# A change to a kernel

A Trainium2 kernel in Tile. Each change is traced through the code before it is run; then its result is given, and at the end why.

## The inputs

From the reference program:

~~~python
D_MODEL = 1024
BATCH = 1
SEQ = 1024
DEPTH = 1
GRID_W = 64
N_MEM = 256
HEAD_DIM = 64
NA_HEADS = 6
NA_WIDTH = NA_HEADS * HEAD_DIM
NA_WIN_ROWS = 8
NA_WIN_COLS = 16
RW_HEADS = 6
RW_WIDTH = RW_HEADS * HEAD_DIM
DECAY_LORA = 64
AAA_LORA = 64
GATE_LORA = 128
MEM_HEADS = 4
MEM_WIDTH = MEM_HEADS * HEAD_DIM
N_BRANCH = 3
N_EXPERTS = 16
EC_CAPACITY = 2
EXPERT_FF = 2 * D_MODEL
RMS_EPS = 1e-6
GN_EPS = 64e-5
IN_WIDTHS = (NA_WIDTH, NA_WIDTH, NA_WIDTH, RW_WIDTH, RW_WIDTH, RW_WIDTH, DECAY_LORA, AAA_LORA, GATE_LORA, MEM_WIDTH, D_MODEL, D_MODEL, D_MODEL)
D_IN = sum(IN_WIDTHS)
kernel_name = 'hybrid_na_rwkv7_mem_ecmoe_encoder'
~~~

The reference program's inputs, by name, type and shape:

~~~text
x: float32 [1, 1024, 1024]
mem: float32 [1, 256, 1024]
norm_mix_g: float32 [1, 1024]
norm_mem_g: float32 [1, 1024]
w_in: float32 [1, 1024, 5888]
na_rpb: float32 [1, 6, 15, 31]
rw_mu_rkv: float32 [1, 2, 3, 384]
rw_mu_w: float32 [1, 2, 64]
rw_mu_a: float32 [1, 2, 64]
rw_w0: float32 [1, 2, 384]
rw_w2: float32 [1, 2, 64, 384]
rw_a0: float32 [1, 2, 384]
rw_a2: float32 [1, 2, 64, 384]
rw_k_k: float32 [1, 384]
rw_k_a: float32 [1, 384]
rw_r_k: float32 [1, 6, 64]
rw_g2: float32 [1, 128, 384]
rw_ln_g: float32 [1, 384]
rw_ln_b: float32 [1, 384]
w_mem_kv: float32 [1, 1024, 512]
w_branch_na: float32 [1, 384, 1024]
w_branch_rw: float32 [1, 384, 1024]
w_branch_mem: float32 [1, 256, 1024]
w_out: float32 [1, 1024, 1024]
norm_ffn_g: float32 [1, 1024]
w_router: float32 [1, 1024, 16]
w_exp_gate: float32 [1, 16, 1024, 2048]
w_exp_up: float32 [1, 16, 1024, 2048]
w_exp_down: float32 [1, 16, 2048, 1024]
norm_final_g: float32 [1024]
~~~

## The kernel

This version passes the check below. Parts that the changes do not touch are left out, as marked.

~~~python
import math
from contextlib import ExitStack
import numpy as np
import concourse.bass as bass
import concourse.tile as tile
from concourse import mybir
from concourse._compat import with_exitstack
import concourse._compat as _compat
def _warn_once_fixed(msg, *args, **kwargs):
    kwargs.pop("level", None)
_compat.warn_once_per_call_stack = _warn_once_fixed
_compat.log.warn_once_per_call_stack = _warn_once_fixed
# ... lines 13 to 19 left out
I32 = mybir.dt.int32
U32 = mybir.dt.uint32
AF = mybir.ActivationFunctionType
OP = mybir.AluOpType
AX = mybir.AxisListType
PSUM = bass.MemoryType.PSUM
DRAM = bass.MemoryType.DRAM
S = 1024
D = 1024
NM = 256
NE = 16
CAP = 128
FF = 2048
KD = 8
NCH = 2
NT = NCH * 64
NSTEP = S // NT
NB = 12 * NCH
CEXP = math.exp(-0.5)
NEG = -1.0e30
RAWB, SPLB = 14, 4
DGE = 8192
# ... lines 42 to 52 stand in the diff
def shape_constants():
    p = np.arange(128)
    f = np.arange(128)
    ph, fh = p // 64, f // 64
    pt, ft = p % 64, f % 64
    same = ph[:, None] == fh[None, :]
    c = {}
    c["ident"] = (p[:, None] == f[None, :])
    c["cent"] = (p[:, None] == f[None, :]) - same / 64.0
    c["ones128"] = same
    t = np.arange(64)
    strict = t[None, :] > pt[:, None]
    incl = t[None, :] >= pt[:, None]
    c["mscore"] = np.concatenate([strict, incl], 1)
    own = ph[:, None, None] == np.arange(2)[None, :, None]
    c["ownin"] = (own & incl[:, None]).reshape(128, 128)
    c["hsel"] = ph[:, None] == np.arange(2)[None, :]
    e = np.zeros((128, 8, 32))
    for i in range(4):
        for q in range(8):
            e[NB * i:NB * i + NB, q, 4 * q + i] = 1.0
    c["eye32"] = e.reshape(128, 256)
    cols, at = [], {}
    n = 0
    for k_, v in c.items():
        v = np.asarray(v, np.float32)
        at[k_] = (n, n + v.shape[1])
        n += v.shape[1]
        cols.append(v)
    return np.ascontiguousarray(np.concatenate(cols, 1)), at
_CARR, _CAT = shape_constants()
_SCAN = np.ones((128, S // 64, 65), np.float32)
_SCAN[:, :, 0] = 0.0
NL = S // 64 * 65
_PAR = {}
def lay(inputs):
    a = {k: np.asarray(v) for k, v in inputs.items()}
    cm = lambda v: np.ascontiguousarray(v.reshape(-1, v.shape[-1] // 128, 128).transpose(2, 0, 1).reshape(128, -1))
    o = {}
    o["x"] = a["x"][0]
    o["mem"] = a["mem"][0]
    w = a["w_in"][0]
    cut = np.cumsum([0, 384, 384, 384, 384, 384, 384, 64, 64, 128, 256, 1024, 1024, 1024])
    s = lambda i: w[:, cut[i]:cut[i + 1]]
    wt = np.concatenate([s(6), s(7), s(8), s(3), s(4), s(5), s(0), s(1), s(2), s(9), s(10), s(11), s(12)], 1)
    tiles = lambda m: np.ascontiguousarray(m.reshape(m.shape[0] // 128, 128, m.shape[1] // 128, 128).transpose(2, 1, 0, 3))
    o["wt"] = tiles(wt)
# ... lines 100 to 106 stand in the diff
           ("rk", cm(a["rw_r_k"].reshape(1, 384))), ("lng", cm(a["rw_ln_g"])), ("lnb", cm(a["rw_ln_b"])),
           ("gffn", cm(a["norm_ffn_g"]))]
    n = 0
    for k, v in par:
        _PAR[k] = (n, n + v.shape[1])
        n += v.shape[1]
    o["par"] = np.ascontiguousarray(np.concatenate([v for _, v in par], 1))
    o["lora"] = np.ascontiguousarray(np.concatenate([a["rw_w2"][0], a["rw_a2"][0]], 1).transpose(1, 0, 2))
    o["g2"] = a["rw_g2"][0]
    o["gmix"], o["gmem"], o["gffn"], o["gfin"] = a["norm_mix_g"], a["norm_mem_g"], a["norm_ffn_g"], a["norm_final_g"][None]
    o["wr"] = np.ascontiguousarray(a["w_router"][0].reshape(8, 128, 16).transpose(1, 0, 2))
    for n, m in (("wg", "w_exp_gate"), ("wu", "w_exp_up")):
        o[n] = a[m][0].reshape(NE, 2, 4, 128, 4, 512).transpose(0, 4, 1, 3, 2, 5)
# ... lines 120 to 135 stand in the diff
    ir = np.clip(kr[None] - r[:, None] + 7, 0, 14)
    ic = np.clip(kc[None] - c[:, None] + 15, 0, 30)
# ... lines 138 to 144 stand in the diff
    dbg = dbg or {}
    V, A, G, PE, SP = nc.vector, nc.scalar, nc.gpsimd, nc.tensor, nc.sync
    LO, UP = slice(0, 64), slice(64, 128)
    dram = ctx.enter_context(tc.tile_pool(name="dram", bufs=1, space=DRAM))
    def scratch(name, shape):
        if name in dbg:
            return dbg[name]
        t = dram.tile(list(shape), F32, name=name)
        return t
    cp = ctx.enter_context(tc.tile_pool(name="cp", bufs=1))
    cst = cp.tile([128, _CARR.shape[1]], F32, name="cst")
    par = cp.tile([128, T["par"].shape[1]], F32, name="par")
    def C(n):
        return cst[:, _CAT[n][0]:_CAT[n][1]]
    def P_(n, i):
        return par[:, _PAR[n][0] + i:_PAR[n][0] + i + 1]
    ident = C("ident")
    mhalf = cp.tile([128, 16], F32, name="mhalf")
    V.memset(mhalf, -0.5)
    def row_b(name, pool):
        t = pool.tile([128, D], F32, name="grow")
        src = T[name]
        A.dma_start(t, bass.AP(tensor=src.tensor, offset=src.offset, ap=[[0, 128], [1, D]]))
        return t
    pz = [scratch(f"pz{d}", (15, 128, S)) for d in range(2)]
    pl = [scratch(f"pl{d}", (3, 128, NL)) for d in range(2)]
    plat = scratch("plat", (1, 128, S))
    pna = scratch("pna", (9, 128, S))
    pmq = scratch("pmq", (2, 128, S))
    pgt = scratch("pgt", (24, 128, S))
    pkv = scratch("pkv", (4, 128, NM))
    bon = [scratch(f"bon{d}", (3, 128, S)) for d in range(2)]
    yrw = [scratch(f"yrw{d}", (3, 128, S)) for d in range(2)]
    acc = scratch("acc", (S, D))
    h2d = scratch("h2d", (S, D))
    def rinv_of(ss, dst, n, inv_n, eps):
        t = cp.tile([128, 16], F32, name="rinv_t", bufs=2)
        V.tensor_scalar(t[:, :n], ss, inv_n, eps, op0=OP.mult, op1=OP.add)
        G.tensor_tensor(dst, t[:, :n], mhalf[:, :n], op=OP.pow)
    def newton(y, x, t):
        V.tensor_scalar(y.bitcast(I32), x.bitcast(I32), 1, None, op0=OP.logical_shift_right)
        V.tensor_scalar(y.bitcast(I32), y.bitcast(I32), -1, 0x5f3759df, op0=OP.mult, op1=OP.add)
        for _ in range(3):
            V.tensor_mul(t, y, y)
            V.scalar_tensor_tensor(t, t, -0.5, x, op0=OP.mult, op1=OP.mult)
            V.scalar_tensor_tensor(y, t, 1.5, y, op0=OP.add, op1=OP.mult)
    def split(pool, raw, shape, name, bufs, eng=None):
        hi = pool.tile(shape, F32R, name=name + "h", bufs=bufs)
        lo = pool.tile(shape, F32R, name=name + "l", bufs=bufs)
        split_to(hi, lo, raw, eng)
        return hi, lo
    def split_to(hi, lo, src, eng=None):
        if eng:
            eng.tensor_copy(hi, src)
        else:
            A.activation(hi, src, AF.Copy)
        V.tensor_sub(lo, src, hi.bitcast(F32))
    def mm3(out_, k_, K, lh, ll, rh, rl):
        PE.matmul(out_, lh, rh, start=(k_ == 0), stop=False)
        PE.matmul(out_, ll, rh, start=False, stop=False)
        PE.matmul(out_, lh, rl, start=False, stop=(k_ == K - 1))
# ... lines 206 to 211 left out
    def norm_T(pool, tps, src, ntile, grow, hi, lo):
        for i in range(ntile):
            with tc.high_priority(PRI):
                xt = pool.tile([128, D], F32, name="xt", bufs=XTB)
                SP.dma_start(xt, src[i * 128:(i + 1) * 128, :])
            sq = pool.tile([128, D], F32, name="sq", bufs=1)
            ss = pool.tile([128, 2], F32, name="ss", bufs=2)
            A.activation(sq, xt, AF.Square, accum_out=ss[:, 0:1])
# ... lines 220 to 222 left out
            for b in range(2):
                p = tps.tile([128, 512], F32, name="tr", bufs=5)
                for k in range(4):
                    PE.transpose(p[:, k * 128:(k + 1) * 128], h[:, (4 * b + k) * 128:(4 * b + k + 1) * 128], ident)
                split_to(hi[:, 4 * b:4 * b + 4, i * 128:(i + 1) * 128], lo[:, 4 * b:4 * b + 4, i * 128:(i + 1) * 128],
                         p.rearrange("p (k t) -> p k t", k=4))
    def project(rawp, w, j0, j1, rh, rl, n, func, scale, dst):
        for j in range(j0, j1):
            with tc.high_priority(100):
                raw = rawp.tile([128, KD, 128], F32, name="wraw", bufs=3)
                SP.dma_start(raw, w[j])
                wh, wl = split(pp, raw, [128, KD, 128], "w", 2)
            for s0 in range(0, n, 512):
                m = min(512, n)
                p = pbank()
                for k in range(KD):
                    mm3(p[:, :m], k, KD, wh[:, k], wl[:, k], rh[:, k, s0:s0 + m], rl[:, k, s0:s0 + m])
                with tc.high_priority():
                    po = pp.tile([128, 512], F32, name="po", bufs=2)
                    A.activation(po[:, :m], p[:, :m], func, scale=scale)
                SP.dma_start(dst[j - j0][:, s0:s0 + m], po[:, :m])
    hhi = pp.tile([128, KD, S], F32R, name="hhi")
    hlo = pp.tile([128, KD, S], F32R, name="hlo")
    with tc.tile_pool(name="wp", bufs=1, side="right", reuse_waits="tile") as wp:
        with (tc.tile_pool(name="np", bufs=1, side="right", reuse_waits="tile") as npool,
              tc.tile_pool(name="tps", bufs=1, space=PSUM, reuse_waits="tile") as tps):
            mhi = npool.tile([128, KD, NM], F32R, name="mhi")
            mlo = npool.tile([128, KD, NM], F32R, name="mlo")
            gm = npool.tile([128, D], F32, name="gm")
            gx = npool.tile([128, D], F32, name="gx")
            for t, nm in ((gm, "gmem"), (gx, "gmix")):
                A.dma_start(t, bass.AP(tensor=T[nm].tensor, offset=T[nm].offset, ap=[[0, 128], [1, D]]))
                if nm == "gmem":
                    A.dma_start(cst, T["cst"])
                    A.dma_start(par, T["par"])
            norm_T(npool, tps, T["mem"], 2, gm, mhi, mlo)
            norm_T(npool, tps, T["x"], 8, gx, hhi, hlo)
            project(wp, T["wkv"], 0, 4, mhi, mlo, NM, AF.Copy, 1.0, pkv)
        with (tc.tile_pool(name="qp", bufs=1, side="right", reuse_waits="tile") as qp,
              tc.tile_pool(name="qps", bufs=1, space=PSUM, reuse_waits="tile") as qps):
# ... lines 263 to 267 left out
            V.tensor_scalar(hka[:, 3:6], kas, -0.5, 1.0, op0=OP.mult, op1=OP.add)
            omu = qp.tile([128, 18], F32, name="omu")
            V.tensor_scalar(omu, par[:, _PAR["mu"][0]:_PAR["mu"][1]], -1.0, 1.0, op0=OP.mult, op1=OP.add)
            omw = qp.tile([128, 2], F32, name="omw")
            V.tensor_scalar(omw, par[:, _PAR["muwa"][0]:_PAR["muwa"][1]], -1.0, 1.0, op0=OP.mult, op1=OP.add)
# ... lines 273 to 275 left out
            for j in range(3):
                V.tensor_scalar(bork[:, j], C("ones128"), P_("rk", j), None, op0=OP.mult)
            lora = qp.tile([128, 2, 384], F32, name="lora")
            A.dma_start(lora, T["lora"])
            scan = qp.tile([128, NL], F32, name="scan")
            A.dma_start(scan, T["scan"])
# ... lines 282 to 284 left out
            def row(n, name, bufs):
                with tc.high_priority():
                    raw = wp.tile([128, KD, 128], F32, name="wraw", bufs=3)
                    SP.dma_start(raw, T["wt"][n])
                    wh, wl = split(pp, raw, [128, KD, 128], "w", 2)
                pf = qp.tile([128, S + 2], F32, name=name, bufs=bufs)
                G.memset(pf[:, 0:S + 2:S + 1], 0.0)
                for s0 in (0, 512):
                    p = pbank()
                    for k in range(KD):
                        mm3(p, k, KD, wh[:, k], wl[:, k], hhi[:, k, s0:s0 + 512], hlo[:, k, s0:s0 + 512])
                    with tc.high_priority():
                        A.activation(pf[:, 1 + s0:513 + s0], p, AF.Copy)
# ... lines 298 to 318 left out
            for j in range(3):
# ... lines 320 to 332 left out
                for d in range(2):
# ... lines 334 to 340 left out
                    rb = qp.tile([128, 8, 2, 64], F32, name="rb", bufs=1)
# ... lines 342 to 379 left out
    rp = rctx.enter_context(tc.tile_pool(name="rp", bufs=1, side="right", reuse_waits="tile"))
# ... lines 381 to 383 left out
        return rps.tile([128, 3, 128], F32, name="tr", bufs=2)
# ... lines 385 to 388 left out
    V.tensor_scalar(nsel, C("hsel"), -1.0, None, op0=OP.mult)
# ... lines 390 to 411 left out
    def load_unit(u):
# ... lines 413 to 416 left out
        pt = rp.tile([128, 12, NT], F32, name="pt", bufs=2)
        SP.dma_start(pt, pz[d][0:12, :, t0:t0 + NT].rearrange("j p t -> p j t"))
        XV = rp.tile([128, 3, NCH, 64], F32, name="XV", bufs=NU + 1)
# ... lines 420 to 423 left out
    def prep(u):
        ld, pt, XV = raw_in.pop(u)
# ... lines 426 to 439 left out
                V.scalar_tensor_tensor(fl(AR[:, :, :, 1, h]), fl(ch(R)), C("hsel")[:, h:h + 1], fl(E[:, :, :, 1:65]), op0=OP.mult, op1=OP.mult)
# ... lines 441 to 510 left out
    def chain(u):
# ... lines 512 to 519 left out
        def keys(c):
            pt = one()
# ... lines 522 to 530 left out
            A.activation(g[UP, :, :, 0, :], pv[UP, :, None, 0:64].to_broadcast([64, 3, 2, 64]), AF.Copy)
            A.activation(g[LO, :, :, 1, :], pv[LO, :, None, 0:64].to_broadcast([64, 3, 2, 64]), AF.Copy)
            bks[c] = bk
        def decay(c):
            sp = rp.tile([128, 3, 64], F32, name="sp", bufs=2)
            for h, q in enumerate((LO, UP)):
                V.tensor_mul(sp[q], gs[c][q, :, 0, h, :], pc[q, :, c].to_broadcast([64, 3, 64]))
            return sp
        keys(0)
        for h in range(2):
            q = slice(64 * h, 64 * h + 32)
            A.activation(LoT[q, :, :, h, 32:64], LT[q, :, :, 32:64], AF.Copy)
        yield
        for c in range(NCH):
            g = gs[c]
            gn = newG()
            gs.append(gn)
            u0 = chb()
            for j in range(3):
                for h, q in enumerate((LO, UP)):
                    PE.matmul(u0[q, j], AR[:, j, c, 0, h, :], g[:, j, 0, h, :], start=True, stop=True)
            u0s = rp.tile([128, 3, 64], F32, name="u0s", bufs=2)
            A.activation(u0s, u0, AF.Copy)
            sp = decay(c)
            yield
            u1 = chb()
            tb = lambda j: Tb[:, c, j].rearrange("p h t -> p (h t)")
            for j in range(3):
                PE.matmul(u1[:, j], tb(j), u0s[:, j], start=(j == 0), stop=False, skip_group_check=True)
            u1s = rp.tile([128, 3, 64], F32, name="u0s", bufs=2)
            A.activation(u1s, u1, AF.Copy)
            yield
            w = chb()
            for j in range(3):
                PE.matmul(w[:, j], LoT[:, c, j].rearrange("p h t -> p (h t)"), u1s[:, j], start=True, stop=True)
            ws = rp.tile([128, 3, 64], F32, name="u0s", bufs=2)
            A.activation(ws, w, AF.Copy)
            yield
            for j in range(3):
                PE.matmul(u1[:, j], tb(j), ws[:, j], start=False, stop=(j == 2), skip_group_check=True)
            V.tensor_copy(g[LO, :, 1, 0, :], u1[LO])
            A.activation(g[UP, :, 1, 1, :], u1[UP], AF.Copy)
            if c + 1 < NCH:
                keys(c + 1)
            yield
            sn = chb()
            for j in range(3):
                for h, q in enumerate((LO, UP)):
                    PE.matmul(sn[q, j], bks[c][:, j, 64 * h:64 * h + 64], g[:, j, 1, h, :], start=True, stop=True)
            for j in range(3):
                for h, q in enumerate((LO, UP)):
                    V.scalar_tensor_tensor(gn[q, j, 0, h, :], sn[q, j], pc[q, j, c], sp[q, j], op0=OP.mult, op1=OP.add)
            y = chb()
            for j in range(3):
                for h, q in enumerate((LO, UP)):
                    PE.matmul(y[q, j], g[:, j, 0, h, :], AR[:, j, c, 1, h, :], start=(j == 0), stop=False, skip_group_check=True)
            for j in range(3):
                for h, q in enumerate((LO, UP)):
                    PE.matmul(y[q, j], g[:, j, 1, h, :], LBs[c][:, j, h, :], start=False, stop=(j == 2), skip_group_check=True)
            if d == 0:
                dst = ysb[:, :, c * 64:c * 64 + 64]
            else:
                e = NT - 1 - c * 64
                dst = ysb[:, :, e:(e - 64 if e >= 64 else None):-1]
            A.activation(dst, y, AF.Copy)
            yield
        Gst[d] = gs[NCH]
        SP.dma_start(yrw[d][:, :, ta:ta + NT].rearrange("j p t -> p j t"), ysb)
        yield
    def fill_gen():
        jobs = []
        for j0, j1, fn, sc_, dst in ((11, 14, AF.Copy, 0.125, pna[0:3]), (14, 20, AF.Copy, 1.0, pna[3:9]),
                                     (20, 22, AF.Copy, 0.125, pmq), (22, 46, AF.Tanh, 0.5, pgt)):
            jobs += [(j, fn, sc_, dst[j - j0]) for j in range(j0, j1)]
        jobs = jobs[:NFILL]
        raws, ops = {}, {}
        def load(n):
            if n < len(jobs):
                raws[n] = pp.tile([128, KD, 128], F32, name="wraw", bufs=1)
                SP.dma_start(raws[n], T["wt"][jobs[n][0]])
        def prepw(n):
            if n < len(jobs):
                ops[n] = split(pp, raws.pop(n), [128, KD, 128], "w", 2)
        pend = []
        def evac():
            while pend:
                p, n, s0 = pend.pop()
                _, fn, sc_, dst = jobs[n]
                po = pp.tile([128, 512], F32, name="po", bufs=2)
                A.activation(po, p, fn, scale=sc_)
                SP.dma_start(dst[:, s0:s0 + 512], po)
# ... lines 622 to 624 left out
        for n in range(len(jobs)):
            wh, wl = ops.pop(n)
            for s0 in (0, 512):
                p = pbank()
                for k in range(KD):
                    for i, (l, r) in enumerate(((wh, hhi), (wl, hhi), (wh, hlo))):
                        PE.matmul(p, l[:, k], r[:, k, s0:s0 + 512], start=(k == 0 and i == 0), stop=(k == KD - 1 and i == 2))
# ... lines 632 to 636 left out
                        yield
                pend.append((p, n, s0))
        evac()
        while True:
            yield
# ... lines 642 to 644 left out
    with tc.manual_schedule():
        fill = fill_gen()
        tail = 0
        next(fill)
        load_unit(0)
        for _ in range(PRE):
            next(fill)
        rows = done = PRE
        for k in range(-2, len(units)):
            gens = []
            if k >= 0:
                gens.append(chain(k))
            if 0 <= k + 1 < len(units):
                gens.append(t_inverse(k + 1))
            if k + 2 < len(units):
                gens.append(prep(k + 2))
            while gens:
                gens = [g for g in gens if next(g, 0) is None]
                rows += (ROW0 if k < 0 else PER_ROW) if k < len(units) - 2 else (NFILL * 48 - RES - tail) / 28
                tail = done if k < len(units) - 2 else tail
                while done < rows:
                    next(fill)
                    done += 1
        for _ in range(NFILL * 48 + 1 - done):
            next(fill)
    rctx.close()
    rps_ctx.close()
    pre_ctx.close()
    pctx.close()
    yctx = ExitStack()
    aps_ctx = ExitStack()
    aps = aps_ctx.enter_context(tc.tile_pool(name="aps", bufs=1, space=PSUM, reuse_waits="tile"))
    ap = yctx.enter_context(tc.tile_pool(name="ap_", bufs=1, side="right", reuse_waits="tile"))
    mqx = ExitStack()
    mp = mqx.enter_context(tc.tile_pool(name="mq", bufs=1, reuse_waits="tile"))
    yh = mp.tile([128, KD, S], F32R, name="yh")
    yl = mp.tile([128, KD, S], F32R, name="yl")
# ... lines 682 to 688 stand in the diff
        lg = gq.tile([128, S], F32, name="lg")
        SP.dma_start(lg, plat[0])
        its = [(t0, j) for t0 in (0, 512) for j in range(3)]
        ld = {}
        def load(n):
            if n < len(its):
                t0, j = its[n]
                ld[n] = []
                for nm, src in (("y0", yrw[0]), ("y1", yrw[1]), ("b0", bon[0]), ("b1", bon[1])):
                    t = gq.tile([128, 512], F32, name=nm, bufs=2)
                    SP.dma_start(t, src[j][:, t0:t0 + 512])
                    ld[n].append(t)
        load(0)
        yield
        for n, (t0, j) in enumerate(its):
            load(n + 1)
            y0, y1, b0, b1 = ld.pop(n)
            G.tensor_tensor(y0, y0, y1, op=OP.add)
            G.tensor_tensor(b0, b0, b1, op=OP.add)
            if n == 0:
                A.activation(lg, lg, AF.Tanh, scale=0.5)
                G.tensor_scalar(lg, lg, 0.5, 0.5, op0=OP.mult, op1=OP.add)
            yield
            yield
            pcb = abank("gn")
            PE.matmul(pcb, C("cent"), y0, start=True, stop=True)
            A.activation(y1, pcb, AF.Copy)
            A.activation(b1, pcb, AF.Square)
            yield
            pn = abank("gn")
            for i in range(4):
                PE.matmul(pn[:, 2 * i:2 * i + 2], b1[:, i * 128:(i + 1) * 128], C("hsel"), start=True, stop=True)
            rn = gq.tile([128, 8], F32, name="grn", bufs=2)
            rinv_of(pn[:, 0:8], rn, 8, 1.0 / 64, 64e-5)
            rb = gq.tile([128, 8, 64], F32, name="grb", bufs=1)
            yield
            yield
            A.activation(rb, rn[:, :, None].to_broadcast([128, 8, 64]), AF.Copy)
            yield
            pb = abank("gn")
            for i in range(4):
                PE.transpose(pb[:, i * 128:(i + 1) * 128], rb[:, 2 * i:2 * i + 2].rearrange("p h t -> p (h t)"), ident)
            V.tensor_mul(y1, y1, pb)
            yield
            A.activation(y1, y1, AF.Identity, bias=P_("lnb", j), scale=P_("lng", j))
            G.tensor_tensor(y1, y1, b0, op=OP.add)
            pg = abank("gn")
            PE.matmul(pg, g2[:, j * 128:(j + 1) * 128], lg[:, t0:t0 + 512], start=True, stop=True)
            yield
            V.tensor_mul(y1, pg, y1)
            yield
# ... lines 740 to 895 stand in the diff
                f, a, b = items[n]
                live[n] = f(a, b)
# ... lines 898 to 906 stand in the diff
                pass
        gqx.close()
    aps_ctx.close()
    yctx.close()
    wbp = mqx.enter_context(tc.tile_pool(name="wbp", bufs=1, reuse_waits="tile"))
    def wbr(dt_):
        with tc.high_priority():
            raw = wbp.tile([128, KD, 128], F32, name="wraw", bufs=2)
            SP.dma_start(raw, T["wbr"][dt_])
            if dt_ >= WB0:
                return split(wbp, raw, [128, KD, 128], "w", 2)
        w = [wbp.tile([128, KD, 128], F32R, name=f"w{v}", bufs=2) for v in "hl"]
        for k in range(0, KD, WBK):
            split_to(*(v[:, k:k + WBK] for v in w), raw[:, k:k + WBK])
        return w
    mctx = ExitStack()
    mps = mctx.enter_context(tc.tile_pool(name="mps", bufs=1, space=PSUM, reuse_waits="tile"))
    rawp = ctx.enter_context(tc.tile_pool(name="rawp", bufs=1, side="right", reuse_waits="tile"))
    wo0 = [[rawp.tile([128, 4, 512], F32R, name=f"raw{2 * v + b}") for b in range(2)] for v in range(2)]
    gs = [[[rawp.tile([128, 4, 512], F32R, name=f"raw{4 + 4 * t + 2 * v + b}") for b in range(2)] for v in range(2)]
          for t in range(2)]
    def mbank(tag="acc", bufs=4):
        return mps.tile([128, 512], F32, name=tag, bufs=bufs)
    def wout_half(n, stage, hs, k0=0, k1=KD):
        for k in range(k0, k1, 2):
            raw = stage.tile([128, KD, 128], F32, name="wraw", bufs=2).rearrange("p (k j) c -> p k (j c)", k=2)
            SP.dma_start(raw, T["wout"][n][:, k:k + 2])
            split_to(*(h[k // 4][:, k % 4:k % 4 + 2] for h in hs), raw)
        return hs
    with tc.tile_pool(name="mt", bufs=1, side="right", reuse_waits="tile") as mt:
        wq = [None, None]
        for dt_ in range(KD):
            wh, wl = wbr(dt_)
            for t0 in range(0, S, 512):
                gt = mt.tile([128, 3, 512], F32, name="gt", bufs=2)
                with tc.high_priority():
                    SP.dma_start(gt, pgt.rearrange("(b d) p t -> d p b t", b=3)[dt_][:, :, t0:t0 + 512])
                m = mt.tile([128, 512], F32, name="m", bufs=1)
                for b, (k0, n) in enumerate(((0, 3), (6, 2), (3, 3))):
                    gb = (0, 2, 1)[b]
                    p = mbank()
                    for k in range(n):
                        mm3(p, k, n, wh[:, k0 + k], wl[:, k0 + k], yh[:, k0 + k, t0:t0 + 512], yl[:, k0 + k, t0:t0 + 512])
                    if b == 0:
                        V.scalar_tensor_tensor(m, gt[:, gb], 1.0, p, op0=OP.add, op1=OP.mult)
                    else:
                        w = mt.tile([128, 512], F32, name="u", bufs=2)
                        V.scalar_tensor_tensor(w, gt[:, gb], 1.0, p, op0=OP.add, op1=OP.mult)
                        G.tensor_tensor(m, m, w, op=OP.add)
                gh, gl = (v[dt_ // 4][:, dt_ % 4] for v in gs[t0 // 512])
                A.activation(gh, m, AF.Copy, scale=0.5)
                V.scalar_tensor_tensor(gl, m, 0.5, gh.bitcast(F32),
                                       op0=OP.mult, op1=OP.subtract)
# ... lines 960 to 963 left out
    def rawt():
        n = nraw[0] % RAWB
        nraw[0] += 1
        return rest.pop(n, None) or (rawp if n < 12 else rawq).tile([128, 2048], F32, name=f"raw{n}")
    def fetch(n, e, f, b):
        raw = rawt()
        SP.dma_start(raw, T[n][e, f, b].rearrange("p a c -> p (a c)"))
        return raw
# ... lines 972 to 982 left out
    affT, affw = (aff[:PH, b * (S // 2):(b + 1) * (S // 2)] for b in range(2))
    G.memset(affT, 0.0)
    with tc.tile_pool(name="tp", bufs=1, reuse_waits="tile") as tp:
        grow = row_b("gffn", tp)
        wr = tp.tile([128, KD, NE], F32, name="wr")
        SP.dma_start(wr, T["wr"])
# ... lines 989 to 993 left out
        for i in range(8):
            SP.dma_start(x2[i], T["x"][i * 128:(i + 1) * 128, :])
        wq[1] = [[tp.tile([128, 4, 512], F32R, name=f"wo1{v}{b}") for b in range(2)] for v in "hl"]
        wrg = tp.tile([128, KD, NE], F32, name="wrg")
        V.tensor_tensor(wrg, wr, par[:, _PAR["gffn"][0]:_PAR["gffn"][1], None].to_broadcast([128, KD, NE]), op=OP.mult)
# ... lines 999 to 1001 left out
        def mm(s_, p, k0, k1):
            n, i = s_ // 8, s_ % 8
            for k in range(k0, k1):
                gh, gl = (v[k // 4][:, k % 4, i % 4 * 128:(i % 4 + 1) * 128] for v in gs[i // 4])
                mm3(p, k, KD, gh, gl,
                    wq[n][0][k // 4][:, k % 4], wq[n][1][k // 4][:, k % 4])
        def add(s_, p):
# ... lines 1009 to 1011 left out
            if n:
                SP.dma_start(acc[i * 128:(i + 1) * 128, :], x2[i])
        def transposed(s_):
            n, i = s_ // 8, s_ % 8
            p = mbank("tr", 2)
            for k in range(4):
                PE.transpose(p[:, k * 128:(k + 1) * 128], x2[i][:, n * 512 + k * 128:n * 512 + (k + 1) * 128], ident)
            hT = tp.tile([128, 4, 128], F32, name="hT", bufs=3)
            A.activation(hT.rearrange("p k t -> p (k t)"), p, AF.Copy)
            aft[s_] = hT
            sq = tp.tile([128, 512], F32, name="sq", bufs=2)
            A.activation(sq, x2[i][:, n * 512:(n + 1) * 512], AF.Square, accum_out=ss[:, i, n:n + 1])
            if n:
                G.tensor_tensor(ss[:, i, 0:1], ss[:, i, 0:1], ss[:, i, 1:2], op=OP.add)
                G.tensor_scalar(ss[:, i, 0:1], ss[:, i, 0:1], 1.0 / D, 1e-6, op0=OP.mult, op1=OP.add)
                G.tensor_tensor(ss[:, i, 2:3], ss[:, i, 0:1], mhalf[:, 0:1], op=OP.pow)
        def logits(s_):
            n, i = s_ // 8, s_ % 8
            hT = aft.pop(s_)
            for k in range(4):
                PE.matmul(pl[:, i], hT[:, k], wrg[:, 4 * n + k], start=(s_ == 0 and k == 0), stop=(s_ == 15 and k == 3),
                          skip_group_check=True)
            if n:
                st = tp.tile([128, 4], F32, name="st", bufs=2)
                af = tp.tile([128, NE], F32, name="af", bufs=2)
                V.tensor_reduce(st[:, 0:1], pl[:, i], axis=AX.X, op=OP.max)
                V.tensor_scalar(st[:, 1:2], st[:, 0:1], ss[:, i, 2:3], -1.0, op0=OP.mult, op1=OP.mult)
                A.activation(af, pl[:, i], AF.Exp, bias=st[:, 1:2], scale=ss[:, i, 2:3], accum_out=st[:, 2:3])
                aft[i] = af, st
        def affinity(i):
            af, st = aft[i]
            V.reciprocal(st[:, 3:4], st[:, 2:3])
            V.tensor_scalar(af, af, st[:, 3:4], None, op0=OP.mult)
        def by_expert(i):
            pa = mps.tile([NE, 128], F32, name="pa", bufs=1)
            PE.transpose(pa, aft.pop(i)[0], ident)
            V.tensor_copy(affT[half[i // 4], i % 4 * 128:(i % 4 + 1) * 128], pa)
        def normalise(i):
# ... lines 1050 to 1053 left out
            else:
                A.activation(h, x2[i], AF.Copy, scale=ss[:, i, 2:3])
                G.tensor_tensor(h, h, grow, op=OP.mult)
                hs.append((i, h))
# ... lines 1058 to 1088 left out
    rawq = ctx.enter_context(tc.tile_pool(name="rawq", bufs=1, side="right", reuse_waits="tile"))
    rest.update((n, rawq.tile([128, 2048], F32, name=f"raw{n}")) for n in range(12, RAWB))
    epx = ExitStack()
    ep = epx.enter_context(tc.tile_pool(name="ep", bufs=1, reuse_waits="tile"))
# ... lines 1093 to 1097 left out
    def piece(n, e, f, b, eng=V):
        raw = first.pop((n, e, f, b), None) or fetch(n, e, f, b)
        hi = ep.tile([128, 2048], F32R, name="ewh", bufs=SPLB)
        lo = ep.tile([128, 2048], F32R, name="ewl", bufs=SPLB)
        A.activation(hi, raw, AF.Copy)
        eng.tensor_tensor(lo, raw, hi.bitcast(F32), op=OP.subtract)
# ... lines 1104 to 1108 left out
        V.max(out=tv[:, 8 * r:8 * r + 8], in_=a)
        if r + 1 < CAP // 8:
            V.match_replace(out=b, in_to_replace=tv[:, 8 * r:8 * r + 8], in_values=a, imm_value=-1.0)
        V.max_index(out=ti[:, 8 * r:8 * r + 8], in_max=tv[:, 8 * r:8 * r + 8], in_values=a)
# ... lines 1113 to 1118 left out
    V.tensor_tensor(keep, lov, hiv, op=OP.is_ge)
    V.tensor_sub(loi, loi, hii)
    V.tensor_tensor(hiv, lov, hiv, op=OP.max)
# ... lines 1122 to 1142 left out
    for k_, (hi, lo) in early.items():
        his[k_], los[k_] = hi, lo
    ts = []
    with tc.tile_pool(name="eps", bufs=1, space=PSUM, reuse_waits="tile") as ps, tc.manual_schedule():
# ... lines 1147 to 1224 left out
        at = 0
        sg = py = None
        for s_ in range(steps + 1):
# ... lines 1228 to 1233 left out
            if s_:
                pt = bank("tr", 2)
# ... lines 1236 to 1300 left out
def kernel(**inputs):
# ... lines 1302 to 1306 left out
    arrays, T = {}, {}
    for name, a in lay({k: inputs[k] for k in _NAMES}).items():
        arrays[f"in_{name}_dram"] = a
        T[name] = nc.dram_tensor(f"in_{name}_dram", a.shape, _mybir.dt.from_np(a.dtype), kind="ExternalInput").ap()
# ... lines 1311 to 1315 left out
~~~

## The check

Each version is built for the chip and then run in the instruction-level simulator with its race detector on. The run must end, and the outputs must be finite and agree with the reference within bounds. A version can fail by a data race, a semaphore race, a deadlock, NaN or inf, wrong values, a read of memory that it has not written, or a refusal by the build. The simulator fills memory that was never written with NaN and refuses most reads of bytes that still belong to an earlier tile. Tile gives a tile its slot at its first write; tiles of one tag take their slots in the order in which the code first writes them, while other ready work may be reordered; a deadlock over slots is found when the kernel is built. The race detector takes semaphore waits and drains, with what follows from them, as order. Queue order serves between TensorE's matmuls and transposes, except in the row-tile case below; on another engine it does not order a compute instruction's write after an earlier compute instruction's read, whatever the distance. It also counts as data races, when nothing orders them, two engines on one PSUM bank and 32-partition quadrant, reads included; two matmuls from different row tiles of one tiling mode into one bank and quadrant; and two Pool instructions in which different Q7 cores both read or both write the same 16 partitions, the cores being counted from each operand's start partition. A wait on an engine's compute instruction covers its earlier compute instructions. Most reads of SBUF or PSUM bytes last written under another tensor's name are refused, padding included.

## Change 1, to the kernel above

~~~diff
--- before.py
+++ after.py
@@ -42,11 +42,11 @@
 LAG = (9, 9, 9, 3, 3, 3, 2, 2, 1)
 WOS = (3, 4, 5, 6)
 NRV = 5
-GN0 = 5
+GN0 = 2
 SCB = 1
 WB0, WBK = 2, 4
-PIPE = (("hi", 6), ("exp", 1), ("recip", 2), ("lo", 6), ("mul", 2), ("score", 0), ("trans", 3), ("mix", 5))
-NB_ = dict(s=2, tr=2, gn=2, av=2)
+PIPE = (("out", 4), ("exp", 1), ("recip", 2), ("score", 0), ("trans", 2), ("mix", 3))
+NB_ = dict(s=2, tr=2, gn=1, av=1)
 PSEQ = "E A | B X | x0 | r0 | s0 o0 x1 | r1 | s1 o1 L | | T"
 PRI, XTB = None, 3
 NFILL, PER_ROW, TROW, PFB, RES, PRE, ROW0 = 35, 7.0, 8, 2, 24, 26, 10
@@ -100,7 +100,7 @@
     o["wkv"] = tiles(a["w_mem_kv"][0])
     o["wbr"] = tiles(np.concatenate([a["w_branch_na"][0], a["w_branch_rw"][0], a["w_branch_mem"][0]], 0))
     o["wout"] = np.ascontiguousarray(a["w_out"][0].reshape(8, 128, 2, 512).transpose(2, 1, 0, 3))
-    o["rpb"] = np.concatenate([window_bias(a["na_rpb"][0], rt, ct) for rt in range(3) for ct in range(3)], 2)
+    o["rpb"] = np.stack([np.concatenate([window_bias(a["na_rpb"][0], rh, ct) for ct in range(3)], 3) for rh in range(2)], 1)
     par = [("mu", cm(a["rw_mu_rkv"][0].reshape(6, 384))),
            ("muwa", np.concatenate([a["rw_mu_w"][0], a["rw_mu_a"][0]], 1).T),
            ("w0", cm(a["rw_w0"][0])), ("a0", cm(a["rw_a0"][0])), ("kk", cm(a["rw_k_k"])), ("ka", cm(a["rw_k_a"])),
@@ -120,16 +120,13 @@
     o["wd"] = a["w_exp_down"][0].reshape(NE, 4, 2, 2, 128, D).transpose(0, 1, 2, 4, 3, 5)
     o["cst"], o["scan"] = _CARR, _SCAN.reshape(128, NL)
     return {k: np.ascontiguousarray(v) for k, v in o.items()}
-NROW, NCOL = (8, 12, 8), (24, 32, 24)
-ROW0S, COL0S = (0, 0, 4, 8), (0, 8, 24, 40)
-RTYPE, CTYPE = (0, 1, 1, 2), (0, 1, 1, 2)
-BOFF = np.cumsum([0] + [r * c for r in NROW for c in NCOL])
-NBIAS = int(BOFF[-1])
+NROW, NCOL, COL0S, CTYPE = 12, (24, 32, 24), (0, 8, 24, 40), (0, 1, 1, 2)
+BOFF = [0, 288, 672, 960]
 WSUM = sum(NCOL[t] for t in CTYPE)
-def window_bias(rpb, rt, ct):
-    rg, cg = (0, 1, 3)[rt], (0, 1, 3)[ct]
-    r, c = 4 * rg + np.arange(4), 16 * cg + np.arange(16)
-    kr, kc = ROW0S[rg] + np.arange(NROW[rt]), COL0S[cg] + np.arange(NCOL[ct])
+def window_bias(rpb, rh, ct):
+    cg = (0, 1, 3)[ct]
+    r, c = 8 * rh + np.arange(8), 16 * cg + np.arange(16)
+    kr, kc = 4 * rh + np.arange(NROW), COL0S[cg] + np.arange(NCOL[ct])
     r0, c0 = np.clip(r - 4, 0, 8), np.clip(c - 8, 0, 48)
     rows, cols = (kr[None] >= r0[:, None]) & (kr[None] < r0[:, None] + 8), (kc[None] >= c0[:, None]) & (kc[None] < c0[:, None] + 16)
     inside = rows[:, None, :, None] & cols[None, :, None, :]
@@ -138,7 +135,7 @@
     t = rpb[:, ir[:, None, :, None], ic[None, :, None, :]]
     out = np.full(t.shape, NEG, np.float32)
     out[:, inside] = t[:, inside]
-    return np.ascontiguousarray(out.reshape(3, 128, -1).transpose(1, 0, 2))
+    return out.reshape(3, 2, 128, -1).transpose(0, 2, 1, 3)
 @with_exitstack
 def block_kernel(ctx: ExitStack, tc: tile.TileContext, T, out, dbg=None, upto=99):
     nc = tc.nc
@@ -682,7 +679,7 @@
     gqx = ExitStack()
     gq = gqx.enter_context(tc.tile_pool(name="gnp", bufs=1, reuse_waits="tile"))
     def abank(tag):
-        return aps.tile([128, 512], F32, name=tag, bufs=NB_[tag])
+        return aps.tile([128, 2, 512] if tag == "s" else [128, 512], F32, name=tag, bufs=NB_[tag])
     def group_norm():
         g2 = gq.tile([128, 384], F32, name="g2")
         SP.dma_start(g2, T["g2"])
@@ -740,156 +737,183 @@
             hi = yh[:, 3 + j, t0:t0 + 512]
             A.activation(hi, y1, AF.Copy)
             G.tensor_tensor(yl[:, 3 + j, t0:t0 + 512], y1, hi.bitcast(F32), op=OP.subtract)
-    na = {}
+    na, bias = {}, {}
+    grid = lambda t: t.rearrange("p (r c) -> p r c", c=64)
+    def bias_load(m):
+        if m < 6:
+            bias[m] = ap.tile([128, 2, BOFF[3]], F32, name="bias", bufs=3)
+            SP.dma_start(bias[m], T["rpb"][m // 2, m % 2])
     def na_load(j):
-        bias = ap.tile([128, NBIAS], F32, name="bias", bufs=2)
         q = ap.tile([128, S], F32, name="q", bufs=2)
         kt = ap.tile([128, S], F32, name="kt", bufs=1)
         VC = ap.tile([128, 16 * WSUM], F32, name="VC", bufs=1)
-        for t, src in ((kt, pna[3 + j]), (q, pna[j]), (bias, T["rpb"][:, j])):
-            SP.dma_start(t, src)
+        SP.dma_start(kt, pna[3 + j])
+        SP.dma_start(q, pna[j])
+        if j == 0:
+            bias_load(0)
         VW = []
         for c0, ct in zip(COL0S, CTYPE):
             at, w = sum(v.shape[1] for v in VW), NCOL[ct]
             VW.append(VC[:, at:at + 16 * w])
-            SP.dma_start(VW[-1].rearrange("p (r c) -> p r c", c=w), pna[6 + j].rearrange("p (r c) -> p r c", c=64)[:, :, c0:c0 + w])
-        VT = ap.tile([128, 4, 4, 128], F32, name="VT", bufs=2)
-        qb = [ap.tile([128, 4, 4, 2, 64], F32R, name=f"qb{v}", bufs=2) for v in "hl"]
+            SP.dma_start(VW[-1].rearrange("p (r c) -> p r c", c=w), grid(pna[6 + j])[:, :, c0:c0 + w])
+        qb = [ap.tile([128, 2, 4, 128], F32R, name=f"qb{v}", bufs=2) for v in "hl"]
         KT = [ap.tile([128, S], F32R, name=f"KT{v}", bufs=2) for v in "hl"]
-        na[j] = bias, KT, qb, VT
+        na[j] = [KT, qb]
+        yield
         yield
         for v in (slice(0, 512), slice(512, 1024)):
             A.activation(KT[0][:, v], kt[:, v], AF.Copy)
-            G.tensor_tensor(KT[1][:, v], kt[:, v], KT[0][:, v].bitcast(F32), op=OP.subtract)
-            yield
-        for cg in range(4):
-            qg = q.rearrange("p (g r c) -> p g r c", g=4, r=4)[:, :, :, 16 * cg:16 * cg + 16]
-            for h in range(2):
-                hi, lo = (v[:, cg, :, h].rearrange("p g (r c) -> p g r c", r=4) for v in qb)
-                V.tensor_scalar(hi, qg, C("hsel")[:, h:h + 1], None, op0=OP.mult)
-                V.scalar_tensor_tensor(lo, qg, C("hsel")[:, h:h + 1], hi.bitcast(F32), op0=OP.mult, op1=OP.subtract)
-                if cg % 2 or not h:
-                    yield
+            (G if j else V).tensor_tensor(KT[1][:, v], kt[:, v], KT[0][:, v].bitcast(F32), op=OP.subtract)
+            yield
+        for rh in range(2):
+            hi, lo = (v[:, rh].rearrange("p g (r c) -> p g r c", c=16) for v in qb)
+            src = q[:, 512 * rh:512 * rh + 512].rearrange("p (r g c) -> p g r c", r=8, g=4)
+            A.activation(hi, src, AF.Copy)
+            (G if j else V).tensor_tensor(lo, src, hi.bitcast(F32), op=OP.subtract)
+            yield
+        VT = ap.tile([128, 4, 4, 128], F32, name="VT", bufs=2)
+        na[j].append(VT)
         for cg in range(4):
             p = abank("tr")
             w = NCOL[CTYPE[cg]]
             for i in range(4):
                 PE.transpose(p[:4 * w, i * 128:(i + 1) * 128], VW[cg][:, 4 * i * w:4 * (i + 1) * w], ident)
-            A.activation(VT[:4 * w, cg], p[:4 * w].rearrange("p (i c) -> p i c", i=4), AF.Copy)
-            yield
-    def na_item(j, g):
-        bias, KT, qb, VT = na[j]
-        rg, cg = g // 4, g % 4
-        w, nc4 = NCOL[CTYPE[cg]], NROW[RTYPE[rg]] // 4
-        r0, c0 = ROW0S[rg], COL0S[cg]
-        n = 4 * nc4 * w
-        b0 = int(BOFF[3 * RTYPE[rg] + CTYPE[cg]])
-        tokens = lambda y: y[:, j].rearrange("p (r c) -> p r c", c=64)[:, 4 * rg:4 * rg + 4, 16 * cg:16 * cg + 16]
+            src, dst = p[:4 * w].rearrange("p (i c) -> p i c", i=4), VT[:4 * w, cg]
+            if cg % 2:
+                V.tensor_copy(dst, src)
+            else:
+                A.activation(dst, src, AF.Copy)
+            if cg % 2:
+                yield
+    def attention(score_of, trans_of, mix_of, tokens):
         o = {}
         def score():
-            s = abank("s")
-            mm3(s[:, :n], 0, 1, *(v[:, cg, rg].rearrange("p h t -> p (h t)") for v in qb),
-                *(v.rearrange("p (r c) -> p r c", c=64)[:, r0:r0 + 4 * nc4, c0:c0 + w] for v in KT))
-            o["sb"] = sb = ap.tile([128, 512], F32, name="sb", bufs=4)[:, :n]
-            o["st"] = st = ap.tile([128, 8], F32, name="st", bufs=4)
-            V.tensor_tensor_reduce(out=sb, in0=s[:, :n], in1=bias[:, b0:b0 + n],
-                                   scale=1.0, scalar=-3.0e38, op0=OP.add, op1=OP.max, accum_out=st[:, 0:1])
-            V.tensor_scalar(st[:, 1:2], st[:, 0:1], -1.0, None, op0=OP.mult)
+            o["st"] = ap.tile([128, 8], F32, name="st", bufs=4)
+            score_of(o)
         def exp():
-            A.activation(o["sb"], o["sb"], AF.Exp, bias=o["st"][:, 1:2], scale=1.0, accum_out=o["st"][:, 2:3])
+            for h in range(2):
+                A.activation(o["sb"][h], o["e"][h], AF.Exp, bias=o["st"][:, 2 + h:3 + h], scale=1.0, accum_out=o["st"][:, 4 + h:5 + h])
         def recip():
-            V.reciprocal(o["st"][:, 3:4], o["st"][:, 2:3])
-        def mul():
-            V.tensor_scalar(o["sb"], o["sb"], o["st"][:, 3:4], None, op0=OP.mult)
+            V.reciprocal(o["st"][:, 6:8], o["st"][:, 4:6])
+            o["rb"] = rb = ap.tile([128, 2, 64], F32, name="rb", bufs=2)
+            G.tensor_copy(rb, o["st"][:, 6:8, None].to_broadcast([128, 2, 64]))
         def trans():
-            p = abank("tr")
-            for k in range(nc4):
-                PE.transpose(p[:4 * w, k * 128:(k + 1) * 128], o["sb"][:, k * 4 * w:(k + 1) * 4 * w], ident)
-            o["pt"] = pt = ap.tile([128, 512], F32, name="pt", bufs=3)
-            A.activation(pt[:4 * w, :128 * nc4], p[:4 * w, :128 * nc4], AF.Copy)
+            trans_of(o)
         def mix():
             o["av"] = av = abank("av")
-            for k in range(nc4):
+            mix_of(o, av)
+            PE.transpose(av[:, 128:256], o["rb"].rearrange("p h c -> p (h c)"), ident)
+            A.activation(o["rb"].rearrange("p h c -> p (h c)"), av[:, 128:256], AF.Copy)
+        def out():
+            y = ap.tile([128, 128], F32, name="y", bufs=3)
+            V.tensor_mul(y, o["av"][:, 0:128], o["rb"].rearrange("p h c -> p (h c)"))
+            y = tokens(y)
+            A.activation(tokens(yh), y, AF.Copy)
+            G.tensor_tensor(tokens(yl), y, tokens(yh).bitcast(F32), op=OP.subtract)
+        return locals()
+    def na_item(j, g):
+        rh, cg = g // 4, g % 4
+        w = NCOL[CTYPE[cg]]
+        r0, c0 = 4 * rh, COL0S[cg]
+        n, m = NROW * w, 4 * w
+        b0 = BOFF[CTYPE[cg]]
+        def tokens(y):
+            if y.ndim == 2:
+                return y.rearrange("p (r c) -> p r c", c=16)
+            return grid(y[:, j])[:, 8 * rh:8 * rh + 8, 16 * cg:16 * cg + 16]
+        def score(o):
+            KT, qb = na[j][:2]
+            s, st = abank("s"), o["st"]
+            for i, (a, b) in enumerate(((0, 0), (1, 0), (0, 1))):
                 for h, q in enumerate((LO, UP)):
-                    PE.matmul(av[q, 0:64], VT[:4 * w, cg, r0 // 4 + k, 64 * h:64 * h + 64],
-                              o["pt"][:4 * w, k * 128 + 64 * h:k * 128 + 64 * h + 64], start=(k == 0), stop=(k == nc4 - 1))
-        def hi():
-            A.activation(tokens(yh), o["av"][:, 0:64].rearrange("p (r c) -> p r c", c=16), AF.Copy)
-        def lo():
-            V.tensor_sub(tokens(yl), o["av"][:, 0:64].rearrange("p (r c) -> p r c", c=16), tokens(yh).bitcast(F32))
-        return locals()
-    kb = [ap.tile([128, 2, 2, NM], F32R, name=f"kb{v}") for v in "hl"]
+                    PE.matmul(s[:, h, :n], qb[a][q, rh, cg], grid(KT[b][q])[:, r0:r0 + NROW, c0:c0 + w], start=(i == 0), stop=(i == 2))
+            sb = ap.tile([128, 2, 384], F32, name="sb", bufs=4)
+            o["e"] = o["sb"] = [sb[:, h, :n] for h in range(2)]
+            for h in range(2):
+                V.tensor_tensor_reduce(out=sb[:, h, :n], in0=s[:, h, :n], in1=bias[2 * j + rh][:, h, b0:b0 + n],
+                                       scale=1.0, scalar=-3.0e38, op0=OP.add, op1=OP.max, accum_out=st[:, h:h + 1])
+            V.tensor_scalar(st[:, 2:4], st[:, 0:2], -1.0, None, op0=OP.mult)
+        def trans(o):
+            o["pt"] = pt = ap.tile([128, 2, 384], F32, name="pt", bufs=3)
+            for h in range(2):
+                p = abank("tr")
+                for k in range(3):
+                    PE.transpose(p[:m, k * 128:(k + 1) * 128], o["sb"][h][:, k * m:(k + 1) * m], ident)
+                if h:
+                    V.tensor_copy(pt[:m, h], p[:m, :384])
+                else:
+                    A.activation(pt[:m, h], p[:m, :384], AF.Copy)
+        def mix(o, av):
+            for k in range(3):
+                for h, q in enumerate((LO, UP)):
+                    PE.matmul(av[q, 0:128], na[j][2][:m, cg, rh + k, 64 * h:64 * h + 64], o["pt"][:m, h, k * 128:(k + 1) * 128],
+                              start=(k == 0), stop=(k == 2))
+        return attention(score, trans, mix, tokens)
+    kb = [ap.tile([128, 2, NM], F32R, name=f"kb{v}") for v in "hl"]
     qm, vms = [], []
     def mem_load():
         kv = ap.tile([128, S], F32, name="kt", bufs=1).rearrange("p (j m) -> p j m", j=4)
-        vms.append(ap.tile([128, 4, 4, 128], F32, name="VT", bufs=2)[:, 0].rearrange("p (m a) t -> p m (a t)", m=2))
         SP.dma_start(kv, pkv.rearrange("j p t -> p j t"))
         raw = [ap.tile([128, S], F32, name="q", bufs=2) for _ in range(2)]
         for j in range(2):
             SP.dma_start(raw[j], pmq[j])
-        qm.extend(ap.tile([128, 2, S], F32R, name=f"qb{v}", bufs=2) for v in "hl")
         yield
-        for h in range(2):
-            V.tensor_scalar(kb[0][:, :, h], kv[:, 0:2], C("hsel")[:, h:h + 1], None, op0=OP.mult)
-            yield
-            V.scalar_tensor_tensor(kb[1][:, :, h], kv[:, 0:2], C("hsel")[:, h:h + 1], kb[0][:, :, h].bitcast(F32), op0=OP.mult, op1=OP.subtract)
-            yield
+        yield
+        A.activation(kb[0], kv[:, 0:2], AF.Copy)
+        G.tensor_tensor(kb[1], kv[:, 0:2], kb[0].bitcast(F32), op=OP.subtract)
+        yield
+        vm = ap.tile([128, 4, 4, 128], F32, name="VT", bufs=2)[:, 0].rearrange("p (m a) t -> p m (a t)", m=2)
+        vms.append(vm)
         for j in range(2):
+            qm.append([ap.tile([128, 2, 4, 128], F32R, name=f"qb{v}", bufs=2).rearrange("p a g t -> p (a g t)") for v in "hl"])
             for v in (slice(0, 512), slice(512, 1024)):
-                A.activation(qm[0][:, j, v], raw[j][:, v], AF.Copy)
-                G.tensor_tensor(qm[1][:, j, v], raw[j][:, v], qm[0][:, j, v].bitcast(F32), op=OP.subtract)
+                A.activation(qm[j][0][:, v], raw[j][:, v], AF.Copy)
+                G.tensor_tensor(qm[j][1][:, v], raw[j][:, v], qm[j][0][:, v].bitcast(F32), op=OP.subtract)
                 yield
-        for m in range(2):
-            p = abank("tr")
-            for j in range(2):
-                PE.transpose(p[:, j * 128:(j + 1) * 128], kv[:, 2 + j, m * 128:(m + 1) * 128], ident)
-            A.activation(vms[0][:, m], p[:, :256], AF.Copy)
-            yield
+            if j == 0:
+                for m in range(2):
+                    p = abank("tr")
+                    for i in range(2):
+                        PE.transpose(p[:, i * 128:(i + 1) * 128], kv[:, 2 + i, m * 128:(m + 1) * 128], ident)
+                    V.tensor_copy(vm[:, m], p[:, :256])
+                    yield
+                yield
     def mem_item(j, i):
         ts = slice(i * 128, (i + 1) * 128)
-        o = {}
-        def score():
-            o["s"] = s = abank("s")
-            mm3(s, 0, 1, *(v[:, j, ts] for v in qm), *(v[:, j].rearrange("p h m -> p (h m)") for v in kb))
-            o["st"] = st = ap.tile([128, 8], F32, name="st", bufs=4)
-            V.tensor_reduce(st[:, 0:2], s.rearrange("p (h m) -> p h m", h=2), axis=AX.X, op=OP.max)
+        def tokens(y):
+            return y if y.ndim == 2 else y[:, 6 + j, ts]
+        def score(o):
+            s, st = abank("s"), o["st"]
+            for i_, (a, b) in enumerate(((0, 0), (1, 0), (0, 1))):
+                for h, q in enumerate((LO, UP)):
+                    PE.matmul(s[:, h, :NM], qm[j][a][q, ts], kb[b][q, j], start=(i_ == 0), stop=(i_ == 2))
+            V.tensor_reduce(st[:, 0:2], s[:, :, :NM], axis=AX.X, op=OP.max)
             V.tensor_scalar(st[:, 2:4], st[:, 0:2], -1.0, None, op0=OP.mult)
-            o["sb"] = ap.tile([128, 2, 256], F32, name="sb", bufs=4)
-        def exp():
-            for h in range(2):
-                A.activation(o["sb"][:, h], o["s"][:, h * 256:(h + 1) * 256], AF.Exp, bias=o["st"][:, 2 + h:3 + h], scale=1.0,
-                             accum_out=o["st"][:, 4 + h:5 + h])
-        def recip():
-            V.reciprocal(o["st"][:, 6:8], o["st"][:, 4:6])
-        def mul():
-            for h in range(2):
-                V.tensor_scalar(o["sb"][:, h], o["sb"][:, h], o["st"][:, 6 + h:7 + h], None, op0=OP.mult)
-        def trans():
+            sb = ap.tile([128, 2, 384], F32, name="sb", bufs=4)
+            o["e"], o["sb"] = ([t[:, h, :NM] for h in range(2)] for t in (s, sb))
+        def trans(o):
+            o["pt"] = pt = ap.tile([128, 2, 384], F32, name="pt", bufs=3)
             p = abank("tr")
             for h in range(2):
                 for m in range(2):
-                    PE.transpose(p[:, (2 * h + m) * 128:(2 * h + m + 1) * 128], o["sb"][:, h, m * 128:(m + 1) * 128], ident)
-            o["pt"] = ap.tile([128, 512], F32, name="pt", bufs=3)
-            A.activation(o["pt"], p, AF.Copy)
-        def mix():
-            o["av"] = av = abank("av")
-            for h, q in enumerate((LO, UP)):
-                for m in range(2):
+                    PE.transpose(p[:, (2 * h + m) * 128:(2 * h + m + 1) * 128], o["sb"][h][:, m * 128:(m + 1) * 128], ident)
+            V.tensor_copy(pt[:, :, :NM], p.rearrange("p (h m) -> p h m", h=2))
+        def mix(o, av):
+            for m in range(2):
+                for h, q in enumerate((LO, UP)):
                     PE.matmul(av[q, 0:128], vms[0][:, m, (2 * j + h) * 64:(2 * j + h + 1) * 64],
-                              o["pt"][:, (2 * h + m) * 128:(2 * h + m + 1) * 128], start=(m == 0), stop=(m == 1))
-        def hi():
-            A.activation(yh[:, 6 + j, ts], o["av"][:, 0:128], AF.Copy)
-        def lo():
-            V.tensor_sub(yl[:, 6 + j, ts], o["av"][:, 0:128], yh[:, 6 + j, ts].bitcast(F32))
-        return locals()
+                              o["pt"][:, h, m * 128:(m + 1) * 128], start=(m == 0), stop=(m == 1))
+        return attention(score, trans, mix, tokens)
     with tc.manual_schedule():
         for _ in na_load(0):
             pass
-        items = [(na_item, j, r) for j in range(3) for r in range(16)] + [(mem_item, j, i) for j in range(2) for i in range(8)]
-        side = {1: na_load(1), 17: na_load(2), 33: mem_load()}
+        for m in (1, 2):
+            bias_load(m)
+        items = [(na_item, j, g) for j in range(3) for g in range(8)] + [(mem_item, j, i) for j in range(2) for i in range(8)]
+        side = {0: na_load(1), 8: na_load(2), 16: mem_load()}
         gn = group_norm()
         live, extra = {}, []
-        for n in range(len(items) + 6):
+        for n in range(len(items) + 5):
             if n in side:
                 extra.append(side[n])
             if n < len(items):
@@ -898,9 +922,12 @@
             for part, lag in PIPE:
                 if n - lag in live:
                     live[n - lag][part]()
-            live.pop(n - 6, None)
+            live.pop(n - 4, None)
+            if n in (3, 7, 11):
+                bias_load(n // 4 + 3)
             extra = [g for g in extra if next(g, 0) is None]
             if n >= GN0:
+                next(gn, 0)
                 next(gn, 0)
         for g in extra + [gn]:
             for _ in g:
~~~

### Trace

1. Hunks in order.
   - Constants: `GN0` becomes 2, `PIPE` gets new parts and lags, and `NB_` drops gn and av to 1.
   - `lay` and `window_bias`: `rpb` is built per (head pair, row half), key rows fixed at 12, `BOFF = [0, 288, 672, 960]`.
   - `abank`: tag "s" becomes [128, 2, 512], two banks per slot.
   - `na_load` and `bias_load`: bias has 3 slots, `qb` becomes [128, 2, 4, 128] without head masking, and `VT` is taken late.
   - `attention`: shared exp, recip, trans, mix and out, with new tags `rb` and `y`.
   - `na_item`, `mem_load` and `mem_item`: one matmul per head half, K=64.
   - Main loop: 24 + 16 items, side loads at 0, 8 and 16, bias loads at 3, 7 and 11, and gn stepped twice per trip.

2. PSUM banks: s is 2 slots of 2 banks = 4, tr 2, gn 1, av 1. The total is 8, exactly the eight banks.

3. Do the two K=64 score matmuls collide? `PE.matmul(s[:, h, :n], qb[a][q, rh, cg], ...)` runs LO (row tile 0) into `s[:, 0]` and UP (row tile 64) into `s[:, 1]`. Each half of s is 512 fp32 = 2 KiB, so the row tiles use different banks. With w=32, n=12·32=384; the widest memory case is 256. Start at i=0 and stop at i=2 is one group per bank. No collision.

4. Bias array: `t` is [6, 8, 16, 12, w], reshaped to (3, 2, 128, 12w) and transposed to (3, 128, 2, 12w). Concatenated on axis 3 this is 288+384+288 = 960; stacked on axis 1, `T["rpb"][m // 2, m % 2]` is [128, 2, 960], matching the tile. For rh=1, queries are rows 8..15 and keys rows 4..15; `r0 = clip(r - 4, 0, 8)` spans 4..8, so every window lies inside. For rh=0, the last window starts at 3 and ends at 10, inside 0..11. The bias's query index is r·16+c with r in 0..7 and c in 0..15.

5. Bias slots: 0, 1 and 2 load before the loop. At n=3, after score of item 3 (last user of `bias[0]`), `bias_load(3)` takes that slot. At n=7, load 4 follows item 7; at n=11, load 5 follows item 11. Item 12 needs `bias[3]`, loaded at n=3. No cycle.

6. Is `qb` filled in the order that the scores, bias and outputs expect? The destination is `v[:, rh].rearrange("p g (r c) -> p g r c", c=16)`, shape [128, 4, 8, 16] (g, r, c). The source is `q[:, 512 * rh:512 * rh + 512].rearrange("p (r g c) -> p r g c", r=8, g=4)`, shape [128, 8, 4, 16] (r, g, c). Both cover 512 contiguous elements in plain order: the destination's strides are 128, 16, 1 and the source's 64, 16, 1. Streamed in dim order, `A.activation(hi, src, AF.Copy)` is therefore a flat copy.

7. Following that with numbers, rh=0 and j=0: destination (g=1, r=0, c=0) is flat 128. It receives q token 128, grid row 2, column 0. The score for cg=1 takes `qb[a][q, 0, 1]` as row 0, column 16, which is token 16. Even cg=0 is wrong: its flat position 16 should be row 1, column 0 (token 64) and gets token 16. The removed code had both sides as (g, r, c), by `q.rearrange("p (g r c) -> p g r c", g=4, r=4)[:, :, :, 16 * cg:...]`.

8. Does a later line undo the order? `grid(KT[b][q])[:, r0:r0 + NROW, c0:c0 + w]` picks keys by cg, bias is by (r, c) of that cg, and `grid(y[:, j])[:, 8 * rh:8 * rh + 8, 16 * cg:16 * cg + 16]` writes outputs to those positions. None applies the inverse permutation. Nearly all neighbourhood queries are therefore scored under another token's position: finite, but wrong.

9. Could the mismatch stop the build instead? Dims 4, 8 against 8, 4 differ, while element counts agree (512 and 512), and `tensor_tensor(lo, src, hi...)` has the same mismatch between its inputs. Printed elementwise calls elsewhere have equal shapes, but no printed line states a shape check, and the Trainium skill does not say. A refusal stays possible.

10. Softmax and rb: `rb` holds 1/sum as [t, h, 64]; its transpose into `av[:, 128:256]` gives [(h c), t], matching `av[q, 0:128]`. The transpose's first-matmul flag clears has_written bits and, by the Trainium skill's PSUM page, not data, so columns 0:128 survive. ACT and DVE both read av's bank, but `V.tensor_mul` reads `rb`, which that ACT copy writes, so a dependency orders them. The multiply has one PSUM input.

11. Ring lifetimes at trip n: out(n-4) precedes recip(n-2) and mix(n-3). Then rb has items n-3 and n-2 live (2 slots), and av has one. st and sb are live for n..n-2 (4 slots), and pt for two items (3 slots). For memory items exp(n-1) reads s before score(n) writes another slot.

12. Side loads. `na_load(1)` starts at n=0: KT at 2 and 3, qb at 4 and 5, VT at 6 and 7; item 8 scores at n=8 and mixes at 11. `na_load(2)` writes KT at 10 over slot 0, last used at n=7, and VT at 14 over slot 0, last mixed at n=10. `mem_load` takes VT at 19, after item 15's mix at 18; its second qb is written at 24, after item 23's score at 23. No deadlock appears.

13. Group norm with one gn bank: pcb, pn, pb and pg are each read by printed instructions before the next `abank("gn")`, so the single slot turns over. SBUF falls: qb loses 16 KiB and kb 4 KiB, against about 14.5 KiB added to bias, sb, pt, rb and y.

14. The tail: 40 items, n to 44, out(39) at n=43 and remaining generators drained. VT index `rh + k` reaches 3 at most.

15. Weighing: the certain fault is the query rearrange of steps 6 to 8, present on every schedule. It feeds permuted queries into all three head pairs with finite data, so the result should differ from the reference. The rival is a builder refusal over the unequal shapes, which the printed lines do not establish. The forecast is wrong values.

Verdict before the run: it gives wrong values (chance of passing: 4 in 100).

### Result

The version passed the check.

## Why change 1 passed

A near version deadlocked:

~~~text
DeadlockException: Deadlock detected!
Tile qbh_9608 (needed by I-9871, InstActivation from kernel.py::868) is waiting for a slot of tag 'qbh' (without tag= or offset=, a tile's tag is its name) of pool 'ap_' (bufs=2); all of that tag's slots are held by qbh_9169, qbh_9605.
If the tiles on a line above must be live at the same time, raise bufs= for their tag or give some of them another tag.
  line 1336, in kernel: with _tile.TileContext(nc) as tc:
~~~

From that version to this one (the hunks that bear on the fault; 5 others are left out):

~~~diff
--- before.py
+++ after.py
@@ -853,10 +854,8 @@
     def mem_load():
         kv = ap.tile([128, S], F32, name="kt", bufs=1).rearrange("p (j m) -> p j m", j=4)
-        vms.append(ap.tile([128, 4, 4, 128], F32, name="VT", bufs=2)[:, 0].rearrange("p (m a) t -> p m (a t)", m=2))
         SP.dma_start(kv, pkv.rearrange("j p t -> p j t"))
         raw = [ap.tile([128, S], F32, name="q", bufs=2) for _ in range(2)]
         for j in range(2):
             SP.dma_start(raw[j], pmq[j])
-            qm.append([ap.tile([128, 2, 4, 128], F32R, name=f"qb{v}", bufs=2).rearrange("p a g t -> p (a g t)") for v in "hl"])
         yield
         yield
@@ -864,16 +863,20 @@
         G.tensor_tensor(kb[1], kv[:, 0:2], kb[0].bitcast(F32), op=OP.subtract)
         yield
+        vm = ap.tile([128, 4, 4, 128], F32, name="VT", bufs=2)[:, 0].rearrange("p (m a) t -> p m (a t)", m=2)
+        vms.append(vm)
         for j in range(2):
+            qm.append([ap.tile([128, 2, 4, 128], F32R, name=f"qb{v}", bufs=2).rearrange("p a g t -> p (a g t)") for v in "hl"])
             for v in (slice(0, 512), slice(512, 1024)):
                 A.activation(qm[j][0][:, v], raw[j][:, v], AF.Copy)
                 G.tensor_tensor(qm[j][1][:, v], raw[j][:, v], qm[j][0][:, v].bitcast(F32), op=OP.subtract)
-                if j == 0 or v.start:
+                yield
+            if j == 0:
+                for m in range(2):
+                    p = abank("tr")
+                    for i in range(2):
+                        PE.transpose(p[:, i * 128:(i + 1) * 128], kv[:, 2 + i, m * 128:(m + 1) * 128], ident)
+                    V.tensor_copy(vm[:, m], p[:, :256])
                     yield
-        for m in range(2):
-            p = abank("tr")
-            for j in range(2):
-                PE.transpose(p[:, j * 128:(j + 1) * 128], kv[:, 2 + j, m * 128:(m + 1) * 128], ident)
-            V.tensor_copy(vms[0][:, m], p[:, :256])
-            yield
+                yield
     def mem_item(j, i):
         ts = slice(i * 128, (i + 1) * 128)
~~~

The tightest place is tag `qbh`, two slots for five tiles: three from `na_load`, two from `mem_load`.

`mem_load` starts at n=16. Its first half writes `qm[0]` at n=19 and 20, over head pair 1's tile, last scored as item 15 at n=15. The next trips hold `V.tensor_copy(vm[:, m], p[:, :256])` at 21 and 22 and the bare `yield` at 23. The first write of `qm[1]` then falls at n=24. Item 23, the last reader of head pair 2's `qb`, issues its score at n=23, so the slot can be freed.

The near version had `if j == 0 or v.start:` before its yield and did the transposes last. Its `qm[1]` was first written at n=21, before the scores of items 22 and 23 were issued. The message fits: `qbh_9608` is likely the second memory tile, `qbh_9605` the first, and `qbh_9169` head pair 2's. The `InstActivation` waits for a slot whose last readers come later in the manual order, likely behind work that needs the same ScalarE queue.

The rule, two slots freed only after their readers, comes from the code and the message. The later `tile()` call alone changes little, since a slot is taken at first write; the moved yields decide.

On a chip. No chip run of this version is shown, and a pass in the simulator leaves that open.

The trace in hindsight. Steps 6 and 7 went wrong. They set down the two views in `A.activation(hi, src, AF.Copy)` as different orders, (g, r, c) against (r, g, c), and deduced a flat copy. The pass refutes that reading: with both sides walked in one order, token 64r+16g+c of a half lands in group g at 16r+c, which is what the bias and `tokens` expect. Step 9 noticed that dims 4, 8 against 8, 4 would be unlike every other printed elementwise call, yet did not go back to recheck the quoted patterns. Writing both views' shapes from the printed lines, and tracing token 16 through them, was the check to make. Step 8's search for an inverse permutation and step 15's "certain fault" fall with it.

Step 12 found the real risk and closed it correctly for `qb` at 24. It misdated one item: `mem_load` takes its `VT` slot at the first write, `V.tensor_copy(vm[:, m], ...)`, at n=21, not at 19. The conclusion stands, since item 15 mixes at n=18.

To carry over. When a side generator refills a two-slot tag inside a manual schedule, count its yields to the trip of each tile's first write and compare that with the trip of the displaced tile's last reader. Before calling a layout wrong, recheck both quoted views by carrying one token through them.
